# A change to a kernel

A Trainium2 kernel in raw Bass. Each change is traced through the code before it is run; then its result is given, and at the end why.

## The inputs

From the reference program:

~~~python
D_MODEL = 1024
BATCH = 1
SEQ = 128
DEPTH = 2
DEC_BATCH = 1
DEC_SEQ = 256
PAST_LEN = 128
GRID_W = 64
EPS = 1e-6
NEG_INF = -1e30
N_HEADS = 8
N_KV_HEADS = 2
GQA_GROUP = N_HEADS // N_KV_HEADS
HEAD_DIM = 64
ATTN_WIDTH = N_HEADS * HEAD_DIM
KV_WIDTH = N_KV_HEADS * HEAD_DIM
WINDOW = 128
BLOCK = 128
ROPE_THETA = 10000.0
SSD_HEADS = 8
SSD_HEADDIM = 64
SSD_WIDTH = SSD_HEADS * SSD_HEADDIM
SSD_GROUPS = 2
D_STATE = 64
BC_WIDTH = SSD_GROUPS * D_STATE
D_CONV = 5
CHUNK = 128
XBC_WIDTH = SSD_WIDTH + 2 * BC_WIDTH
MIX_WIDTH = ATTN_WIDTH + SSD_WIDTH
IN_WIDTH = ATTN_WIDTH + 2 * KV_WIDTH + XBC_WIDTH + SSD_WIDTH + 2 * SSD_HEADS
N_EXPERTS = 16
N_EXPERT_GROUPS = 4
EXPERTS_PER_GROUP = N_EXPERTS // N_EXPERT_GROUPS
TOP_K = 2
D_FF = 256
kernel_name = 'hybrid_diffusion_ssd_swa_moe_step'
~~~

The reference program's inputs, by name, type and shape:

~~~text
x_prompt: float32 [1, 128, 1024]
x_sample: float32 [1, 256, 1024]
cache_k: float32 [1, 2, 128, 2, 64]
cache_v: float32 [1, 2, 128, 2, 64]
state_ssm: float32 [1, 2, 2, 8, 64, 64]
c: float32 [1, 1024]
c_ctx: float32 [1024]
norm1_w: float32 [2, 1024]
norm2_w: float32 [2, 1024]
final_norm_w: float32 [1024]
w_ada: float32 [2, 1024, 6144]
b_ada: float32 [2, 6144]
w_in: float32 [2, 1024, 2064]
conv_w: float32 [2, 5, 768]
conv_b: float32 [2, 768]
attn_sink: float32 [2, 8]
dt_bias: float32 [2, 2, 8]
a_log: float32 [2, 2, 8]
d_skip: float32 [2, 8]
ssd_norm_w: float32 [2, 512]
w_out: float32 [2, 1024, 1024]
w_router: float32 [1024, 16]
router_bias: float32 [16]
w_gate: float32 [2, 16, 1024, 256]
w_up: float32 [2, 16, 1024, 256]
w_down: float32 [2, 16, 256, 1024]
~~~

## The kernel

This version passes the check below. Parts that the changes do not touch are left out, as marked.

~~~python
import concourse.bass as bass
from concourse import mybir
from contextlib import ExitStack
import numpy as np
P = 128
DM = 1024
KT = DM // P
DEPTH = 2
NT = 3
H = 8
HD = 64
KVH = 2
# ... lines 13 to 21 left out
E = 16
F = 256
CAP = 128
HALF = CAP // 2
FIXED = 4
# ... lines 27 to 31 left out
ADA_U, IN_U, OUT_U, MOE_U = 12, 4, 2, 24
# ... lines 33 to 52 left out
NB = len(BLOCKS)
# ... lines 54 to 62 left out
NEG = -1e30
SCALE = HD ** -0.5
def hybrid_step(nc, x_prompt, x_sample, cache_k, cache_v, state_ssm, c, c_ctx, norm1_w, norm2_w,
# ... lines 66 to 68 left out
    fp32, bf16, i32, u32 = mybir.dt.float32, mybir.dt.bfloat16, mybir.dt.int32, mybir.dt.uint32
# ... lines 70 to 73 left out
    with ctx:
        def sb(name, *shape):
            return ctx.enter_context(nc.sbuf_tensor(name, [P, *shape], fp32))
        def sem(name):
            return ctx.enter_context(nc.semaphore(name))
        ring = sb("ring", SLOTS, UNIT)
        x = sb("x", NT, DM)
        xn = sb("xn", NT, DM)
        mixed = xn
        acc = xn
        hT = sb("hT", KT, NT * P)
# ... lines 85 to 92 left out
        gate_at = ((xpad[:, 0:DM], xpad[:, DM:2 * DM]),
                   (xpad[:, 2 * DM:3 * DM], conv[:, :, :].rearrange("p m w -> p (m w)")[:, DM:2 * DM]))
        scT = conv[:, :, :].rearrange("p m w -> p (m w)")[:, 0:3 * 512].rearrange("p (n c) -> p n c", n=3)
        xs_tok = sb("xs_tok", NT, 512)
# ... lines 97 to 102 left out
        kz = xs_tok[:, :, :].rearrange("p t c -> p (t c)")[:, 0:2 * 4 * P].rearrange("p (a k c) -> p a k c", a=2, k=4)
        work = sb("work", 4, 512)
        xg = [ssd[:, i * DM:(i + 1) * DM] for i in range(3)] + [
# ... lines 106 to 111 stand in the diff
            "p (b t c) -> p b t c", b=4, t=NT)
        ident = sb("ident", P)
# ... lines 114 to 119 left out
        tok_id = ctx.enter_context(nc.sbuf_tensor("tok_id", [P, NT, 2], bf16))
        e_row = sb("e_row", E)
        idx = ctx.enter_context(nc.sbuf_tensor("idx", [P, E], u32))
        y_idx = ctx.enter_context(nc.sbuf_tensor("y_idx", [P, 2, NT], u32))
        rounds = ctx.enter_context(nc.sbuf_tensor("rounds", [P, DEPTH], i32))
        gw = sb("gw", 2, NT)
        wt = sb("wt", 2, NT)
# ... lines 127 to 136 left out
        modT = sb("modT", DEPTH, 48, 2)
        amod = sb("amod", 2 * DEPTH, KT, 2)
        wr = sb("wr", KT, E)
# ... lines 140 to 149 left out
        ss = sb("ss", 5, NT)
        rstd = sb("rstd", 5, NT)
# ... lines 152 to 171 left out
        ranks = qT[:, 2, :, :].rearrange("p a c -> p (a c)")
        count, count_key, rank = ranks[:, 0:E], ranks[:, 16:16 + E], ranks[:, 32:32 + RANKED]
        cap_row, base_row = ranks[:, 48:48 + E], ranks[:, 64:64 + E]
# ... lines 175 to 183 stand in the diff
        s_rows, s_x, s_small, s_state = sem("rows_landed"), sem("x_landed"), sem("small_landed"), sem("state_landed")
        s_snw, s_fnw = sem("snw_landed"), sem("fnw_landed")
        s_const = sem("consts_made")
        s_pool, s_dve = sem("pool_step"), sem("dve_step")
        s_zero, s_ctxs, s_order = sem("borders_zeroed"), sem("ctx_state_copied"), sem("expert_order_made")
        s_prmT, s_prm, s_cT, s_a = sem("prm_transposed"), sem("prm_copied"), sem("c_silu"), sem("a_made")
        s_ada, s_row, s_rowT, s_mod = (sem(n) for n in (
            "ada_mm", "ada_rows_copied", "ada_transposed", "mod_made"))
        s_ss, s_rstd, s_xn, s_tr, s_hA, s_hD = (sem(n) for n in (
# ... lines 193 to 206 left out
        s_sto, s_stoc, s_yoff, s_cdec, s_seg, s_dexp, s_scm, s_y = (sem(n) for n in (
            "state_out_transposed", "state_out_copied", "yoff_mm", "decay_rows", "seg_made", "decay_exp",
            "decay_scores", "y_mm"))
        s_brows = sem("bada_rows_landed")
        s_yv, s_gss, s_grs, s_ssd = (sem(n) for n in (
            "y_skip_made", "gated_sumsq", "gated_rstd", "ssd_done"))
        s_gt, s_gtc, s_gst = sem("gate_transposed"), sem("gate_cols_copied"), sem("gate_rows_stored")
        s_gate = [sem(f"gates_landed{w}") for w in range(2)]
# ... lines 215 to 221 stand in the diff
            "slot_tokens_made", "result_rows_made"))
        s_bt, s_btc, s_h = sem("h_transposed_back"), sem("h_rows_copied"), sem("h_rows_stored")
        gathered = [sem(f"gathered{i}") for i in range(4)]
        s_tx, s_xgc, s_gu, s_sil, s_hid, s_th, s_htc, s_dn, s_yc = (sem(n) for n in (
            "xg_transposed", "xgT_copied", "gate_up_mm", "silu_done", "hid_made", "hid_transposed",
            "hidT_copied", "down_mm", "y_copied"))
        y_stored = [sem(f"y_stored{i}") for i in range(2)]
        combined = [sem(f"results_gathered{i}") for i in range(NT)]
        RESULT_STEPS = 11
        s_rounds, o_pass, o_step, o_rows, o_add, o_c, o_pos, o_sel, o_c0 = (sem(n) for n in (
            "rounds_counted", "over_passed", "over_step", "over_rows", "over_added", "over_results", "over_positions", "over_column", "over_ids_copied"))
        o_oh, o_idm, o_idx, o_w, o_g, o_tx, o_xgc, o_gu, o_sil, o_hid, o_th, o_htc, o_dn, o_yc, o_yst = (
# ... lines 234 to 236 left out
        s_y_out, s_yst, s_out = sem("final_made"), sem("y_stored"), sem("stored")
        def slot(u):
            return ring[:, u % SLOTS, :].rearrange("p (k n) -> p k n", k=KT)
# ... lines 240 to 249 left out
        def grp(t):
            return min(t, 1)
# ... lines 252 to 254 left out
        router_psum = bank[7][:, 128:128 + NT * E]
        exp_rows = work[0:E, 0, 0:NT * P]
        PV_BANK = (5, 6, 5)
        ADA_BANK = 7
# ... lines 259 to 264 stand in the diff
        F0, F1, F2, F3, F4 = 100, 450, 550, 650, 1000
        rows = lambda w: w.rearrange("l (k p) -> (l k) p", p=P)
        by_row = lambda w: w.rearrange("(p k) f -> p (k f)", k=KT)
        done_rounds = {}
        def overflow(eng, l, step, start=None, stop=None, end=None):
# ... lines 270 to 285 left out
        def _(sp):
            def used(u):
                kind, n = ORDER[u]
                if kind == "ada":
                    return s_ada, n + 1
                if kind == "in":
# ... lines 292 to 298 stand in the diff
            def load(s, parts):
                for dst, src in parts:
                    sp.dma_start(dst, src).then_inc(landed[s], 16)
            def columns(u, w):
                v = w.rearrange("(k p) n -> p k n", p=P)
                if u >= SLOTS:
                    sp.wait_ge(*used(u - SLOTS))
# ... lines 306 to 322 left out
            for l in range(DEPTH):
# ... lines 324 to 343 left out
                sp.wait_ge(s_dn, NB * (l + 1))
                def again(e, q):
                    sp.wait_ge(o_dn, q + 1)
# ... lines 347 to 349 left out
                    sp.dma_start(ring[:, OVER_DN, 0:2 * DM].rearrange("p (f n) -> p f n", f=2),
                                 w_down[l, e].rearrange("(f p) n -> p f n", p=P)).then_inc(o_w, 16)
                def all_used(steps):
# ... lines 353 to 358 stand in the diff
                sp.dma_start(dst, xn[:, t, :]).then_inc(s_yst, 16)
            sp.wait_ge(s_yst, 16 * NT)
            sp.wait_ge(s_out, 16 * STORES * DEPTH)
        @block.gpsimd
        def _(pool):
            n = [0]
            def step(ins):
                n[0] += 1
                ins.then_inc(s_pool, 1)
                pool.wait_ge(s_pool, n[0])
# ... lines 369 to 400 left out
            for l in range(DEPTH):
# ... lines 402 to 453 left out
                for b in range(NB):
                    pool.wait_ge(s_idx, 2 * l + (1 if b < FIXED else 2))
                    if NB * l + b >= 4:
                        pool.wait_ge(s_tx, NB * l + b - 3)
                    pool.indirect_dma_start(
                        out=xg[b % 4], out_offset=None, in_=h_rows[:, :],
# ... lines 460 to 489 stand in the diff
            dma = act.dma_start
            act.sem_inc(s_yc, 2)
            for b in range(2):
                act.sem_inc(y_stored[b], 16)
            for dst, src in (
# ... lines 495 to 497 left out
                dma(dst, src).then_inc(s_rows, 16)
# ... lines 499 to 519 left out
            for dst, src in small:
                dma(dst, src).then_inc(s_small, 16)
# ... lines 522 to 549 stand in the diff
                act.wait_ge(s_gt, l + 1)
                act.activation(gate_cols[:, 0:n, :],
                               bank[ADA_BANK][0:2 * KT, 0:n * P].rearrange("r (n c) -> r n c", n=n),
                               ACT.Copy).then_inc(s_gtc, 1)
                act.wait_ge(s_gtc, l + 1)
                for g in range(2):
                    dma(gate_dram[k:k + n, g].rearrange("n b c -> b n c"), gate_cols[g::2, 0:n, :]).then_inc(s_gst, 16)
# ... lines 557 to 559 left out
                for w in range(2):
                    for g in range(2):
# ... lines 562 to 571 stand in the diff
                for t in range(NT):
                    act.wait_ge(s_q, NT * l + t + 1)
                    act.activation(qkv[:, t, 0:AW].rearrange("p (j a d) -> p a j d", a=2, d=HD),
                                   bank[t][:, :].rearrange("p (a j d) -> p a j d", a=2, d=HD),
                                   ACT.Copy).then_inc(s_qc, 1)
# ... lines 577 to 606 left out
                for t in range(NT):
                    nk = P if t == 0 else 3 * P
                    act.wait_ge(s_nm, NT * l + t + 1)
                    for h in range(H):
                        act.activation(probs[:, h, 0:nk], probs[:, h, 0:nk], ACT.Exp, scale=SCALE,
                                       bias=nm[:, t, h:h + 1], accum_out=rs[:, t, h:h + 1]).then_inc(s_exp, 1)
# ... lines 613 to 615 left out
                for i in range(4):
                    act.wait_ge(s_xtr, 5 * l + i + 1)
                    dst = xs_tok[:, i, :] if i < NT else b_tok[:, :, :].rearrange("p t c -> p (t c)")
# ... lines 619 to 644 left out
                for k in range(12):
# ... lines 646 to 648 left out
                    act.activation(work[:, k % 2, :], work[:, k % 2, :], ACT.Exp, scale=-1.0).then_inc(s_dexp, 1)
                    if k == 8:
                        ada_rows(l + 1)
                gates(l)
# ... lines 653 to 667 stand in the diff
                def silu(e, b):
                    act.wait_ge(s_gu, e + (NB * l + 1))
                    act.activation(sil[:, b, :], bank[b][:, 0:F], ACT.Silu).then_inc(s_sil, 1)
                def store(e, b, turn):
                    act.wait_ge(s_dn, e + (NB * l + 1))
                    act.wait_ge(y_stored[b], 16 * turn + (16 * (NB // 2) * l + 16))
                    for hf in range(2):
                        act.activation(y_rows[:, b, hf * 512:(hf + 1) * 512], bank[5 + hf][:, :],
                                       ACT.Copy).then_inc(s_yc, 1)
# ... lines 677 to 684 left out
                silu(NB - 1, 1)
                if l == DEPTH - 1:
# ... lines 687 to 699 stand in the diff
                    act.wait_ge(o_gu, q + 1)
                    act.activation(sil[:, 0, :], bank[0][:, 0:F], ACT.Silu).then_inc(o_sil, 1)
                    act.wait_ge(o_dn, q + 2)
                    for hf in range(2):
# ... lines 704 to 713 stand in the diff
            def step(ins):
                n[0] += 1
                ins.then_inc(s_dve, 1)
                dve.wait_ge(s_dve, n[0])
            dve.sem_inc(o_add, 1)
# ... lines 719 to 733 left out
            def modulation(i):
# ... lines 735 to 743 left out
                ins.then_inc(s_mod, 1)
                dve.wait_ge(s_mod, i + 1)
                if i == 0:
                    dve.wait_ge(s_prm, 1)
                for k in range(2 * DEPTH):
                    l, w = k // 2, k % 2
                    if a < 48 * l + 24 * w + 16 <= b:
                        dve.scalar_tensor_tensor(
# ... lines 752 to 776 stand in the diff
                for t in range(NT):
# ... lines 778 to 786 left out
                for m in range(XM):
                    dve.wait_ge(s_xbcc, XM * l + m + 1)
                    tap = lambda k: prm[:, 48 + 30 * l + 6 * k + m:49 + 30 * l + 6 * k + m]
                    bias = prm[:, 108 + 6 * l + m:109 + 6 * l + m]
# ... lines 791 to 813 left out
                def masked(t, h):
# ... lines 815 to 817 left out
                    dve.tensor_tensor_reduce(out=probs[:, h, 0:nk], in0=bank[(8 * t + h) % 3][:, 0:nk],
                                             in1=amask[:, m0:m0 + nk // P, :].rearrange("p a b -> p (a b)"),
                                             scale=1.0, scalar=2 * NEG, op0=ALU.add, op1=ALU.max,
# ... lines 821 to 877 left out
                def finish(t):
# ... lines 879 to 895 left out
                    for g in range(2):
                        zg = z[:, g * 256:(g + 1) * 256]
                        ins = dve.tensor_tensor_reduce(out=work[:, 2, g * 256:(g + 1) * 256], in0=zg, in1=zg, scale=1.0,
                                                       scalar=0.0, op0=ALU.mult, op1=ALU.add,
                                                       accum_out=gss[:, t, g:g + 1])
# ... lines 901 to 915 left out
                for kt in sorted(set(range(KT)) - set(MIX_ACT)):
# ... lines 917 to 932 stand in the diff
                dve.wait_ge(s_ret, l + 1)
                step(dve.tensor_scalar(R(0), router_psum, 1.0, None, ALU.add))
                step(dve.reciprocal(R(0), R(0)))
# ... lines 936 to 962 left out
                dve.tensor_tensor(R(5), R(3), R(2), ALU.add).then_inc(s_sel, 1)
# ... lines 964 to 967 left out
                                         op0=ALU.mult, op1=ALU.add)
# ... lines 969 to 975 stand in the diff
                    dve.tensor_tensor(onehot[:, e, :, :], rep(slots_f[:, :], NT), bc(rt[:, 1, :, e], CAP),
# ... lines 977 to 991 left out
                for b in range(FIXED, NB):
                    p, part = BLOCKS[b]
                    dve.wait_ge(s_idm, NB * l + b - 3)
                    w = CAP // len(part)
                    for i, k in enumerate(part):
                        last = dve.tensor_tensor(onehot[:, b % 4, :, i * w:(i + 1) * w], rep(slots_f[:, 0:w], NT),
# ... lines 998 to 1004 stand in the diff
                    step(dve.tensor_tensor(E3(R(6)), E3(R(1)), rep(base_row, NT), ALU.add))
                    for i, chosen in enumerate((3, 2)):
                        step(dve.tensor_tensor(R(5), R(chosen), R(0), ALU.mult))
                        dve.tensor_reduce(R(4)[:, 12 + 4 * i:12 + 4 * i + NT].unsqueeze(2), rt[:, 5, :, :],
                                          AX.X, ALU.add)
# ... lines 1010 to 1017 stand in the diff
                    dve.tensor_reduce(gw[:, 0, :].unsqueeze(2), rt[:, 6, :, :], AX.X, ALU.add)
                    step(dve.tensor_tensor(R(7), R(2), R(0), ALU.mult))
# ... lines 1020 to 1032 left out
                    for k in range(1, MORE):
                        step(dve.tensor_scalar(R(4)[:, 10:11], top, float(k * CAP), None, ALU.is_gt))
# ... lines 1035 to 1041 stand in the diff
                    for hf in range(2):
                        dve.tensor_copy(xgT[:, b, hf * 512:(hf + 1) * 512], bank[3 + hf][:, :]).then_inc(s_xgc, 1)
# ... lines 1044 to 1070 left out
                def again(e, q):
# ... lines 1072 to 1076 left out
                    dve.tensor_copy(R(4)[:, 16:17], bank[7][:, 64:65]).then_inc(o_c0, 1)
                    dve.wait_ge(o_c0, q + 1)
                    dve.tensor_tensor(idx[:, 0:1], R(4)[:, 16:17], bank[7][:, 65:66], ALU.add).then_inc(o_idx, 1)
                    dve.wait_ge(o_tx, q + 1)
                    dve.tensor_copy(xgT[:, 0, 0:512], bank[3][:, :])
                    dve.tensor_copy(xgT[:, 0, 512:1024], bank[4][:, :]).then_inc(o_xgc, 1)
                    dve.wait_ge(o_sil, q + 1)
                    dve.tensor_tensor(hid[:, 0, :], sil[:, 0, :], bank[0][:, F:2 * F], ALU.mult).then_inc(o_hid, 1)
# ... lines 1085 to 1125 stand in the diff
            pe.sem_inc(o_dn, 1)
            def arrived(u):
                pe.wait_ge(landed[u % SLOTS], 32 * (u // SLOTS + 1))
            pe.wait_ge(s_const, 1)
            pe.wait_ge(s_rows, 16 * 6)
            tr(bank[0][:, 0:120], prm_rows[0:120, :], ident[0:120, 0:120]).then_inc(s_prmT, 1)
# ... lines 1132 to 1149 left out
            def ada_columns(i):
                n = 2 * (ADA_CUT[i] - (0, *ADA_CUT)[i])
                pe.wait_ge(s_row, i + 1)
                for blk in range(ADA_BLK):
# ... lines 1154 to 1170 stand in the diff
                    last = tr(bank[ADA_BANK][0:2 * KT, k * P:(k + 1) * P],
                              modT[:, ll, 24 * w + 16:24 * w + 24, :].rearrange("p b g -> p (b g)"), ident[:, :])
# ... lines 1173 to 1175 left out
            tr(bank[1][:, 0:96], bada_rows[0:96, :], ident[0:96, 0:96]).then_inc(s_prmT, 1)
            ada(ADA_CUT[0])
            pe.wait_ge(s_iota, 2)
# ... lines 1179 to 1188 stand in the diff
                arrived(u + 1)
                if l == 0:
# ... lines 1191 to 1224 left out
                for t in range(NT):
# ... lines 1226 to 1231 left out
                    src = qkv[:, 0, 0:512] if t == 0 else rot[:, t - 1, 0:512]
# ... lines 1233 to 1382 left out
                for kt in range(KT):
# ... lines 1384 to 1387 left out
                    for t in range(NT):
                        last = tr(bank[MIX_BANK[kt]][:, t * P:(t + 1) * P], mixed[:, t, kt * P:(kt + 1) * P],
                                  ident[:, :])
# ... lines 1391 to 1418 stand in the diff
                mm(pos[:, E:2 * E], ones_b, chosen_b[:, 0, :], start=False, stop=False)
                for a in range(NT - 1):
                    last = mm(pos[:, 2 * E:3 * E], ones_b, chosen_b[:, a, :], start=False, stop=a == NT - 2)
                for a in range(NT):
                    last = mm(bank[7][:, 96:96 + E], ones_b, chosen_b[:, a, :], start=a == 0, stop=a == NT - 1)
# ... lines 1424 to 1430 stand in the diff
                    pe.wait_ge(s_oh, NB * l + e + 1)
                    slot_tokens(e % 4, e, s_idm)
# ... lines 1433 to 1538 left out
~~~

## The check

Each version is built for the chip and then run in the instruction-level simulator with its race detector on. The run must end, and the outputs must be finite and agree with the reference within bounds. A version can fail by a data race, a semaphore race, a deadlock, NaN or inf, wrong values, a read of memory that it has not written, or a refusal by the build. The simulator fills memory that was never written with NaN and refuses most reads of bytes that still belong to an earlier tile.

## Change 1, to the kernel above

~~~diff
--- before.py
+++ after.py
@@ -106,6 +106,7 @@
             rot[:, :, :].rearrange("p a c -> p (a c)")[:, 0:DM]]
         xgT = work[:, :, :].rearrange("p (b a) c -> p b (a c)", b=2)
         fnw = xgT[:, 1, :]
+        first_y = (xg[3], xgT[:, 0, :], xs_tok[:, :, :].rearrange("p t c -> p (t c)")[:, 0:DM])
         sil, hid, hidT = (xs_tok[:, i, :].rearrange("p (b c) -> p b c", b=2) for i in range(3))
         y_rows = qkv[:, :, :].rearrange("p t c -> p (t c)")[:, 0:2 * DM].rearrange("p (b c) -> p b c", b=2)
         onehot = conv[:, :, :].rearrange("p m w -> p (m w)")[:, 0:4 * NT * P // 2].bitcast(bf16).rearrange(
@@ -175,9 +176,12 @@
         order = ranks[:, 96:96 + RANKED].bitcast(i32)
         perm = ranks[:, 112:112 + RANKED * RANKED].rearrange("p (r e) -> p r e", r=RANKED)
         perm_tmp = ranks[:, 256:256 + RANKED * RANKED].rearrange("p (r e) -> p r e", r=RANKED)
+        over_wt = ranks[:, 440:440 + 2 * NT].rearrange("p (i t) -> p i t", i=2)
+        over_idx = ranks[:, 448:448 + 2 * NT].bitcast(u32).rearrange("p (i t) -> p i t", i=2)
         ranked_pos = ranks[:, 400:400 + NT * RANKED].rearrange("p (t r) -> p t r", t=NT)
         h_rows = nc.dram_tensor("h_rows", [NT * P, DM], fp32)
-        y_exp = nc.dram_tensor("y_exp", [E * CAP, DM], fp32)
+        y_exp = nc.dram_tensor("y_exp", [NB * CAP, DM], fp32)
+        y_over = nc.dram_tensor("y_over", [E * CAP, DM], fp32)
         gate_dram = nc.dram_tensor("gate_rows", [2 * DEPTH, 2, KT, P], fp32)
         bank = [ctx.enter_context(nc.psum_tensor(f"bank{i}", [P, 512], fp32)) for i in range(8)]
         landed = [sem(f"landed{i}") for i in range(SLOTS)]
@@ -215,7 +219,7 @@
         s_mt, s_mA, s_mD, s_o, s_oc, s_x1 = (sem(n) for n in (
             "mixed_transposed", "mixT_by_act", "mixT_by_dve", "out_mm", "out_gated", "x_updated"))
         s_r, s_re, s_ret = sem("router_mm"), sem("router_exp"), sem("router_exp_transposed")
-        s_w1, s_fin, s_xa, s_x2 = (sem(n) for n in ("second_weighted", "moe_gated", "moe_added", "x_complete"))
+        s_w1, s_fin, s_xa = (sem(n) for n in ("second_weighted", "moe_gated", "moe_added"))
         o_gated = sem("over_gated")
         s_iota, s_sel, s_pos, s_oh, s_idm, s_idx, s_yidx = (sem(n) for n in (
             "iotas_made", "experts_chosen", "positions_mm", "onehot_made", "ids_mm",
@@ -259,6 +263,9 @@
         MIX_BANK = (5, 6, 7, 1, 2, 0, 3, 4)
         MIX_ACT = (0, 1, 2, 3, 5)
         g_psum = lambda g: bank[5][:, 96:96 + NT * P] if g else bank[6][:, 0:NT * P]
+        NORM_BANK = (((3, 4), (5, 6), (7, 3)), ((6, 7), (0, 1), (6, 7)))
+        BACK_BANK = ((3, 4), (5, 0), (1, 6))
+        ROUTER_BANK = 2
         STORES = 2 + 4
         onesP = one[:, 0:1].broadcast_to([P, P])
         ones_b = one_b[:, 0:1].broadcast_to([P, P])
@@ -292,7 +299,8 @@
                     l, j = divmod(n, IN_U)
                     return ((s_q, NT * (l + 1)), (s_xbc, XM * l + 2), (s_xbc, XM * (l + 1)), (s_z, NT * (l + 1)))[j]
                 if kind == "out":
-                    return s_o, 3 * n + 3
+                    l, j = divmod(n, OUT_U)
+                    return s_o, 2 * NT * l + 5 + j
                 l, j = divmod(n, MOE_U)
                 pair, k = divmod(j, 3)
                 return (s_gu, NB * l + GU_BLOCK[2 * pair + k] + 1) if k < 2 else (s_dn, NB * l + DN_BLOCK[pair] + 1)
@@ -353,6 +361,8 @@
                     sp.wait_ge(o_dn, steps + 1)
                     sp.sem_inc(o_pass, 1)
                 overflow(sp, l, again, end=all_used)
+                if l + 1 < DEPTH:
+                    sp.wait_ge(combined[NT - 1], 32 * (l + 1))
             for t in range(NT):
                 sp.wait_ge(s_y_out, t + 1)
                 dst = y_prompt[0] if t == 0 else y_sample[0, (t - 1) * P:t * P, :]
@@ -460,30 +470,31 @@
                         in_offset=bass.IndirectOffsetOnAxis(ap=idx[:, b:b + 1], axis=0)
                     ).then_inc(gathered[b % 4], 16)
                 pool.wait_ge(s_tx, NB * (l + 1))
+                def result(dst, src, rows_of):
+                    return pool.indirect_dma_start(
+                        out=dst, out_offset=None, in_=src[:, :],
+                        in_offset=bass.IndirectOffsetOnAxis(ap=rows_of, axis=0))
                 def gather_again(e, q):
                     pool.wait_ge(o_idx, q + 1)
                     pool.sem_inc(o_pass, 1)
                     pool.indirect_dma_start(
                         out=xg[0], out_offset=None, in_=h_rows[:, :],
                         in_offset=bass.IndirectOffsetOnAxis(ap=idx[:, 0:1], axis=0)).then_inc(o_g, 16)
-                for b in range(2):
-                    pool.wait_ge(y_stored[b], 16 * (NB // 2) * (l + 1) + 16)
-                pool.wait_ge(s_yidx, l + 1)
-                def result(dst, i, t, blocks):
-                    return pool.indirect_dma_start(
-                        out=dst, out_offset=None, in_=y_exp[0:blocks * CAP, :],
-                        in_offset=bass.IndirectOffsetOnAxis(ap=y_idx[:, i, t:t + 1], axis=0))
-                for t in range(NT):
-                    result(xg[t], 0, t, NB).then_inc(combined[t], 16)
-                    result(acc[:, t, :], 1, t, NB).then_inc(combined[t], 16)
                 def gather_results(k):
                     pool.wait_ge(o_yst, 16 * E * k + 16 * E)
                     pool.wait_ge(o_rows, k + 1)
                     for j in range(2 * NT):
                         pool.wait_ge(o_add, 2 * NT * k + j + 1)
                         pool.sem_inc(o_pass, 1)
-                        result(xg[0], j % 2, j // 2, E).then_inc(o_c, 16)
+                        result(xg[0], y_over, over_idx[:, j % 2, j // 2:j // 2 + 1]).then_inc(o_c, 16)
+                    pool.wait_ge(o_add, 2 * NT * (k + 1) + 1)
                 overflow(pool, l, gather_again, stop=gather_results)
+                pool.wait_ge(s_yidx, l + 1)
+                for b in range(2):
+                    pool.wait_ge(y_stored[b], 16 * (NB // 2) * (l + 1) + 16)
+                for t in range(NT):
+                    result(first_y[t], y_exp, y_idx[:, 0, t:t + 1]).then_inc(combined[t], 16)
+                    result(acc[:, t, :], y_exp, y_idx[:, 1, t:t + 1]).then_inc(combined[t], 16)
             norm_rstd(2 * DEPTH)
         @block.scalar
         def _(act):
@@ -522,28 +533,27 @@
             def ada_rows(i):
                 act.wait_ge(s_ada, ADA_CUT[i])
                 act.activation(ada_part, bank[ADA_BANK][:, :], ACT.Copy).then_inc(s_row, 1)
-            def sumsq(k):
+            def sumsq(k, t):
                 l = (k - 1) // 2
-                if k == 0:
+                if k % 2:
+                    act.wait_ge(s_x1, 2 * NT * l + 2 * t + 2)
+                    act.wait_ge(s_mt, KT * (l + 1))
+                elif k:
+                    act.wait_ge(s_xa, NT * l + t + 1)
+                else:
                     act.wait_ge(s_x, 32)
-                for t in range(NT):
-                    if k % 2:
-                        act.wait_ge(s_x1, 6 * l + 4 + t)
-                        act.wait_ge(s_mt, KT * (l + 1))
-                    elif k:
-                        act.wait_ge(s_x2, NT * (k // 2 - 1) + t + 1)
-                    act.activation(xn[:, t, :], x[:, t, :], ACT.Square,
-                                   accum_out=ss[:, k, t:t + 1]).then_inc(s_ss, 1)
-            def modulated(k):
+                act.activation(xn[:, t, :], x[:, t, :], ACT.Square,
+                               accum_out=ss[:, k, t:t + 1]).then_inc(s_ss, 1)
+            def modulated(k, t):
                 l, w = k // 2, k % 2
                 act.wait_ge(s_amod, k + 1)
-                for kt in range(0, KT, 2):
-                    act.wait_ge(s_tr, KT * k + kt + 1)
-                    for g, (a, b) in enumerate(((0, P), (P, 3 * P))):
-                        last = act.activation(hT[:, kt, a:b], bank[kt][:, a:b], ACT.Identity,
-                                              bias=modT[:, l, 24 * w + kt, g:g + 1],
-                                              scale=amod[:, k, kt, g:g + 1])
-                    last.then_inc(s_hA, 1)
+                act.wait_ge(s_tr, 2 * NT * k + 2 * t + 1)
+                for kt in range(KT // 2):
+                    last = act.activation(hT[:, kt, t * P:(t + 1) * P],
+                                          bank[NORM_BANK[w][t][0]][:, kt * P:(kt + 1) * P], ACT.Identity,
+                                          bias=modT[:, l, 24 * w + kt, grp(t):grp(t) + 1],
+                                          scale=amod[:, k, kt, grp(t):grp(t) + 1])
+                last.then_inc(s_hA, 1)
             def gates(l):
                 n = len(GATES[l])
                 k = 2 * DEPTH - 1 if l else 0
@@ -562,10 +572,12 @@
                         dma(gate_at[w][g], gate_dram[2 * l + w, g].rearrange("b c -> (b c)").partition_broadcast(P)
                             ).then_inc(s_gate[w], 16)
             for l in range(DEPTH):
-                sumsq(2 * l)
                 if l == 0:
+                    for t in range(NT):
+                        sumsq(0, t)
                     ada_rows(0)
-                modulated(2 * l)
+                    for t in range(NT):
+                        modulated(0, t)
                 if l == 0:
                     act.wait_ge(s_small, 16 * SMALL)
                     act.activation(vec[:, :, 16:32], vec[:, :, 16:32], ACT.Exp).then_inc(s_a, 1)
@@ -653,15 +665,19 @@
                 for kt in MIX_ACT:
                     act.wait_ge(s_mt, KT * l + kt + 1)
                     act.activation(hT[:, kt, :], bank[MIX_BANK[kt]][:, 0:3 * P], ACT.Copy).then_inc(s_mA, 1)
-                sumsq(2 * l + 1)
-                modulated(2 * l + 1)
+                sumsq(2 * l + 1, 0)
+                for t in range(NT):
+                    if t:
+                        modulated(2 * l + 1, t - 1)
+                        sumsq(2 * l + 1, t)
+                modulated(2 * l + 1, NT - 1)
                 act.wait_ge(s_r, l + 1)
-                act.activation(exp_rows, bank[0][0:E, 0:NT * P], ACT.Exp, scale=-1.0).then_inc(s_re, 1)
+                act.activation(exp_rows, bank[ROUTER_BANK][0:E, 0:NT * P], ACT.Exp, scale=-1.0).then_inc(s_re, 1)
                 for t in range(NT):
                     for hf in range(2):
                         act.wait_ge(s_bt, 6 * l + 2 * t + hf + 1)
                         act.activation(xn[:, t, :].rearrange("p (k q) -> p k q", k=KT)[:, :, hf * HALF:(hf + 1) * HALF],
-                                       bank[1 + 2 * t + hf][:, :].rearrange("p (q k) -> p k q", k=KT),
+                                       bank[BACK_BANK[t][hf]][:, :].rearrange("p (q k) -> p k q", k=KT),
                                        ACT.Copy).then_inc(s_btc, 1)
                     act.wait_ge(s_btc, 6 * l + 2 * t + 2)
                     dma(h_rows[t * P:(t + 1) * P, :], xn[:, t, :]).then_inc(s_h, 16)
@@ -687,13 +703,8 @@
                     dma(fnw, final_norm_w.partition_broadcast(P)).then_inc(s_fnw, 16)
                 store(NB - 2, 0, NB // 2 - 1)
                 store(NB - 1, 1, NB // 2 - 1)
-                act.wait_ge(s_yidx, l + 1)
-                for t in range(NT):
-                    act.wait_ge(combined[t], 32 * (l + 1))
-                    act.activation(acc[:, t, :], acc[:, t, :], ACT.Copy, scale=wt[:, 1, t:t + 1]).then_inc(s_w1, 1)
                 def results_read(k):
-                    for t in range(NT):
-                        act.wait_ge(combined[t], 32 * (l + 1))
+                    act.wait_ge(y_stored[0], 16 * (NB // 2) * (l + 1) + 16)
                     act.wait_ge(o_add, 2 * NT * k + 1)
                     act.sem_inc(o_pass, 1)
                 def again(e, q):
@@ -704,10 +715,23 @@
                         act.activation(y_rows[:, 0, hf * 512:(hf + 1) * 512], bank[5 + hf][:, :],
                                        ACT.Copy).then_inc(o_yc, 1)
                     act.wait_ge(o_yc, 2 * q + 2)
-                    dma(y_exp[bass.ds(e * CAP, CAP), :], y_rows[:, 0, :]).then_inc(o_yst, 16)
+                    dma(y_over[bass.ds(e * CAP, CAP), :], y_rows[:, 0, :]).then_inc(o_yst, 16)
                     act.wait_ge(o_yst, 16 * q + 16)
                 overflow(act, l, again, start=results_read)
-            sumsq(2 * DEPTH)
+                def weighted(t):
+                    act.wait_ge(combined[t], 32 * (l + 1))
+                    act.activation(acc[:, t, :], acc[:, t, :], ACT.Copy, scale=wt[:, 1, t:t + 1]).then_inc(s_w1, 1)
+                k = 2 * (l + 1)
+                act.wait_ge(s_yidx, l + 1)
+                weighted(0)
+                for t in range(NT):
+                    if t + 1 < NT:
+                        weighted(t + 1)
+                    sumsq(k, t)
+                    if t and l + 1 < DEPTH:
+                        modulated(k, t - 1)
+                if l + 1 < DEPTH:
+                    modulated(k, NT - 1)
         @block.vector
         def _(dve):
             n = [0]
@@ -752,25 +776,26 @@
                             out=amod[:, k, :, :], in0=modT[:, l, 24 * w + 8:24 * w + 16, :], scalar=1.0,
                             in1=bc(prm[:, 16 * w + 8 * l:16 * w + 8 * l + 8], 2), op0=ALU.add, op1=ALU.mult
                         ).then_inc(s_amod, 1)
-            def normed(k):
-                for t in range(NT):
-                    dve.wait_ge(s_rstd, NT * k + t + 1)
-                    dve.tensor_scalar(xn[:, t, :], x[:, t, :], rstd[:, k, t:t + 1], None,
-                                      ALU.mult).then_inc(s_xn, 1)
-            def modulated(k):
+            def normed(k, t):
+                dve.wait_ge(s_rstd, NT * k + t + 1)
+                dve.tensor_scalar(xn[:, t, :], x[:, t, :], rstd[:, k, t:t + 1], None, ALU.mult).then_inc(s_xn, 1)
+            def modulated(k, t):
                 l, w = k // 2, k % 2
                 dve.wait_ge(s_amod, k + 1)
-                for kt in range(1, KT, 2):
-                    dve.wait_ge(s_tr, KT * k + kt + 1)
-                    for g, (a, b) in enumerate(((0, P), (P, 3 * P))):
-                        last = dve.tensor_scalar(hT[:, kt, a:b], bank[kt][:, a:b], amod[:, k, kt, g:g + 1],
-                                                 modT[:, l, 24 * w + kt, g:g + 1], ALU.mult, ALU.add)
-                    last.then_inc(s_hD, 1)
+                dve.wait_ge(s_tr, 2 * NT * k + 2 * t + 2)
+                for kt in range(KT // 2, KT):
+                    last = dve.tensor_scalar(hT[:, kt, t * P:(t + 1) * P],
+                                             bank[NORM_BANK[w][t][1]][:, kt % 4 * P:(kt % 4 + 1) * P],
+                                             amod[:, k, kt, grp(t):grp(t) + 1],
+                                             modT[:, l, 24 * w + kt, grp(t):grp(t) + 1], ALU.mult, ALU.add)
+                last.then_inc(s_hD, 1)
             for l in range(DEPTH):
-                normed(2 * l)
                 if l == 0:
+                    for t in range(NT):
+                        normed(0, t)
                     modulation(0)
-                modulated(2 * l)
+                    for t in range(NT):
+                        modulated(0, t)
                 if l == 0:
                     dve.wait_ge(s_a, 1)
                     step(dve.tensor_scalar(vec[:, :, 16:32], vec[:, :, 16:32], -1.0, None, ALU.mult))
@@ -917,16 +942,21 @@
                     dve.wait_ge(s_mt, KT * l + kt + 1)
                     dve.tensor_copy(hT[:, kt, :], bank[MIX_BANK[kt]][:, 0:3 * P]).then_inc(s_mD, 1)
                 dve.wait_ge(s_gate[0], 32 * (l + 1))
-                for k in range(6):
-                    hf, t = k // 3, k % 3
-                    dve.wait_ge(s_o, 6 * l + k + 1)
-                    dve.tensor_tensor(work[:, k % 4, :], bank[k][:, :],
-                                      gate_at[0][grp(t)][:, hf * 512:(hf + 1) * 512], ALU.mult).then_inc(s_oc, 1)
-                    dve.wait_ge(s_oc, 6 * l + k + 1)
-                    xx = x[:, t, hf * 512:(hf + 1) * 512]
-                    dve.tensor_tensor(xx, xx, work[:, k % 4, :], ALU.add).then_inc(s_x1, 1)
-                normed(2 * l + 1)
-                modulated(2 * l + 1)
+                def gated(t):
+                    for hf in range(2):
+                        k = 2 * t + hf
+                        dve.wait_ge(s_o, 6 * l + k + 1)
+                        dve.tensor_tensor(work[:, k % 4, :], bank[k][:, :],
+                                          gate_at[0][grp(t)][:, hf * 512:(hf + 1) * 512], ALU.mult).then_inc(s_oc, 1)
+                        dve.wait_ge(s_oc, 6 * l + k + 1)
+                        xx = x[:, t, hf * 512:(hf + 1) * 512]
+                        dve.tensor_tensor(xx, xx, work[:, k % 4, :], ALU.add).then_inc(s_x1, 1)
+                for t in range(NT):
+                    gated(t)
+                    if t:
+                        modulated(2 * l + 1, t - 1)
+                    normed(2 * l + 1, t)
+                modulated(2 * l + 1, NT - 1)
                 R = lambda i: rt[:, i, :, :].rearrange("p t e -> p (t e)")
                 G4 = lambda v: v.rearrange("p (a j) -> p a j", j=4)
                 E3 = lambda v: v.rearrange("p (t e) -> p t e", e=E)
@@ -969,7 +999,7 @@
                 step(dve.tensor_tensor(R(1), bank[7][:, 0:NT * E], R(5), ALU.mult))
                 def slot_tokens(a, b):
                     dve.wait_ge(s_idm, NB * l + b)
-                    v = bank[0 if a else 7][:, 64:64 + 2 * NB].rearrange("p (e i) -> p e i", i=2)
+                    v = bank[ROUTER_BANK if a else 7][:, 64:64 + 2 * NB].rearrange("p (e i) -> p e i", i=2)
                     step(dve.tensor_copy(R(4)[:, 16 + a:16 + b], v[:, a:b, 0]))
                     dve.tensor_tensor(idx[:, a:b], R(4)[:, 16 + a:16 + b], v[:, a:b, 1], ALU.add).then_inc(s_idx, 1)
                 for e in range(FIXED):
@@ -998,7 +1028,7 @@
                                                  bc(ranked_pos[:, :, RANK_AT[p][k]], w), ALU.is_equal)
                     last.then_inc(s_oh, 1)
                 slot_tokens(FIXED, NB)
-                def result_rows(step):
+                def result_rows(step, idx_of, wt_of):
                     dve.tensor_tensor(E3(R(0)), E3(R(1)), rep(cap_row, NT), ALU.is_le)
                     step(dve.tensor_scalar(R(6), R(1), 1.0, None, ALU.is_ge))
                     step(dve.tensor_tensor(R(0), R(0), R(6), ALU.mult))
@@ -1010,8 +1040,8 @@
                         step(dve.tensor_tensor(R(7), R(5), R(6), ALU.mult))
                         step(dve.tensor_reduce(R(4)[:, 4 * i:4 * i + NT].unsqueeze(2), rt[:, 7, :, :],
                                                AX.X, ALU.add))
-                        dve.tensor_tensor(wt[:, i, :], gw[:, i, :], R(4)[:, 12 + 4 * i:12 + 4 * i + NT], ALU.mult)
-                        step(dve.tensor_copy(y_idx[:, i, :], R(4)[:, 4 * i:4 * i + NT]))
+                        dve.tensor_tensor(wt_of[:, i, :], gw[:, i, :], R(4)[:, 12 + 4 * i:12 + 4 * i + NT], ALU.mult)
+                        step(dve.tensor_copy(idx_of[:, i, :], R(4)[:, 4 * i:4 * i + NT]))
                 top = R(4)[:, 8:9]
                 def combination():
                     step(dve.tensor_tensor(R(6), R(3), R(0), ALU.mult))
@@ -1035,7 +1065,7 @@
                         step(dve.tensor_tensor(R(4)[:, 9:10], R(4)[:, 9:10], R(4)[:, 10:11], ALU.add))
                     dve.tensor_copy(rounds[:, l:l + 1], R(4)[:, 9:10]).then_inc(s_rounds, 1)
                     dve.wait_ge(s_rounds, l + 1)
-                    result_rows(step)
+                    result_rows(step, y_idx, wt)
                     dve.sem_inc(s_yidx, 1)
                 def copy_rows(e, b):
                     dve.wait_ge(s_tx, e + (NB * l + 1))
@@ -1085,41 +1115,60 @@
                     dve.wait_ge(o_th, q + 1)
                     dve.tensor_copy(hidT[:, 0, :], bank[2][:, 0:F]).then_inc(o_htc, 1)
                 dve.wait_ge(s_gate[1], 32 * (l + 1))
-                for t in range(NT):
-                    a = acc[:, t, :]
-                    dve.wait_ge(s_w1, NT * l + t + 1)
-                    dve.wait_ge(combined[t], 32 * (l + 1))
-                    step(dve.scalar_tensor_tensor(out=a, in0=xg[t], scalar=wt[:, 0, t:t + 1], in1=a,
-                                                  op0=ALU.mult, op1=ALU.add))
-                    dve.tensor_tensor(a, a, gate_at[1][grp(t)], ALU.mult).then_inc(s_fin, 1)
-                    dve.wait_ge(s_fin, NT * l + t + 1)
-                    dve.tensor_tensor(x[:, t, :], x[:, t, :], a, ALU.add).then_inc(s_xa, 1)
-                dve.wait_ge(s_xa, NT * (l + 1))
                 def add_results(k):
                     n = [0]
                     def round_step(ins):
                         n[0] += 1
                         ins.then_inc(o_step, 1)
                         dve.wait_ge(o_step, k * RESULT_STEPS + n[0])
-                    result_rows(round_step)
+                    result_rows(round_step, over_idx, over_wt)
                     assert n[0] == RESULT_STEPS
                     dve.sem_inc(o_rows, 1)
                     for j in range(2 * NT):
                         t, i = j // 2, j % 2
                         dve.wait_ge(o_c, 16 * 2 * NT * k + 16 * (j + 1))
-                        dve.scalar_tensor_tensor(out=acc[:, t, :], in0=xg[0], scalar=wt[:, i, t:t + 1],
+                        dve.scalar_tensor_tensor(out=acc[:, t, :], in0=xg[0], scalar=over_wt[:, i, t:t + 1],
                                                  in1=gate_at[1][grp(t)], op0=ALU.mult, op1=ALU.mult).then_inc(o_gated, 1)
                         dve.wait_ge(o_gated, 2 * NT * k + j + 1)
                         dve.tensor_tensor(x[:, t, :], x[:, t, :], acc[:, t, :], ALU.add).then_inc(o_add, 1)
                         dve.wait_ge(o_add, 2 * NT * k + j + 2)
                     dve.sem_inc(o_pass, 1)
                 overflow(dve, l, again, start=next_round, stop=add_results)
-                dve.sem_inc(s_x2, NT)
-            dve.wait_ge(s_fnw, 16)
-            for t in range(NT):
-                dve.wait_ge(s_rstd, 2 * DEPTH * NT + t + 1)
-                dve.scalar_tensor_tensor(out=xn[:, t, :], in0=x[:, t, :], scalar=rstd[:, 2 * DEPTH, t:t + 1],
-                                         in1=fnw, op0=ALU.mult, op1=ALU.mult).then_inc(s_y_out, 1)
+                def weighted(t):
+                    a = acc[:, t, :]
+                    dve.wait_ge(s_w1, NT * l + t + 1)
+                    dve.wait_ge(combined[t], 32 * (l + 1))
+                    step(dve.scalar_tensor_tensor(out=a, in0=first_y[t], scalar=wt[:, 0, t:t + 1], in1=a,
+                                                  op0=ALU.mult, op1=ALU.add))
+                def gated_result(t):
+                    a = acc[:, t, :]
+                    dve.tensor_tensor(a, a, gate_at[1][grp(t)], ALU.mult).then_inc(s_fin, 1)
+                def added(t):
+                    dve.wait_ge(s_fin, NT * l + t + 1)
+                    dve.tensor_tensor(x[:, t, :], x[:, t, :], acc[:, t, :], ALU.add).then_inc(s_xa, 1)
+                def final(t):
+                    dve.wait_ge(s_rstd, 2 * DEPTH * NT + t + 1)
+                    dve.scalar_tensor_tensor(out=xn[:, t, :], in0=x[:, t, :], scalar=rstd[:, 2 * DEPTH, t:t + 1],
+                                             in1=fnw, op0=ALU.mult, op1=ALU.mult).then_inc(s_y_out, 1)
+                k = 2 * (l + 1)
+                if l == DEPTH - 1:
+                    dve.wait_ge(s_fnw, 16)
+                weighted(0)
+                gated_result(0)
+                added(0)
+                for t in range(NT):
+                    if t + 1 < NT:
+                        weighted(t + 1)
+                    if l == DEPTH - 1:
+                        final(t)
+                    else:
+                        normed(k, t)
+                    if t + 1 < NT:
+                        gated_result(t + 1)
+                    if l < DEPTH - 1:
+                        modulated(k, t)
+                    if t + 1 < NT:
+                        added(t + 1)
         @block.tensor
         def _(pe):
             mm, tr = pe.matmul, pe.transpose
@@ -1154,17 +1203,23 @@
                     last = mm(bank[ADA_BANK][:, n * blk:n * (blk + 1)], ada_part[:, blk * P:(blk + 1) * P],
                               fold[:, 0:n], start=True, stop=True)
                 last.then_inc(s_rowT, 1)
-            def norm_transposes(k):
-                for t in range(NT):
-                    pe.wait_ge(s_xn, NT * k + t + 1)
-                for kt in range(KT):
-                    if k % 2 == 0 and kt == ADA_BANK:
-                        pe.wait_ge(s_mod, k // 2 + 1)
-                    for t in range(NT):
-                        last = tr(bank[kt][:, t * P:(t + 1) * P], xn[:, t, kt * P:(kt + 1) * P], ident[:, :])
+            def norm_ready(k, t):
+                pe.wait_ge(s_hA, NT * k + t + 1)
+                pe.wait_ge(s_hD, NT * k + t + 1)
+            def norm_transposes(k, t):
+                if k == 0 and t == 2:
+                    pe.wait_ge(s_mod, 1)
+                if k % 2 and t == 1:
+                    pe.wait_ge(s_oc, 2 * NT * (k // 2) + 2)
+                if t == 2:
+                    norm_ready(k, 0)
+                pe.wait_ge(s_xn, NT * k + t + 1)
+                for hf in range(2):
+                    for j in range(4):
+                        kt = 4 * hf + j
+                        last = tr(bank[NORM_BANK[k % 2][t][hf]][:, j * P:(j + 1) * P], xn[:, t, kt * P:(kt + 1) * P],
+                                  ident[:, :])
                     last.then_inc(s_tr, 1)
-                pe.wait_ge(s_hA, 4 * (k + 1))
-                pe.wait_ge(s_hD, 4 * (k + 1))
             def gate_rows(l):
                 pe.wait_ge(s_mod, l + 2)
                 for k, (ll, w) in enumerate(GATES[l]):
@@ -1179,10 +1234,13 @@
             ada_columns(0)
             for l in range(DEPTH):
                 u = IN_AT[l]
-                norm_transposes(2 * l)
                 tok = lambda kt, t: hT[:, kt, t * P:(t + 1) * P]
+                norm_transposes(2 * l, 0)
                 arrived(u)
                 for t in range(NT):
+                    if t + 1 < NT:
+                        norm_transposes(2 * l, t + 1)
+                    norm_ready(2 * l, t)
                     for kt in range(KT):
                         last = mm(bank[t][:, :], tok(kt, t), slot(u)[:, kt, :], start=kt == 0, stop=kt == KT - 1)
                     last.then_inc(s_q, 1)
@@ -1391,28 +1449,47 @@
                     last.then_inc(s_mt, 1)
                 pe.wait_ge(s_mA, len(MIX_ACT) * (l + 1))
                 pe.wait_ge(s_mD, (KT - len(MIX_ACT)) * (l + 1))
-                for hf in range(2):
-                    arrived(u + hf)
-                    for t in range(NT):
+                k = 2 * l + 1
+                def projected(t):
+                    for hf in range(2):
+                        if t == 0:
+                            arrived(u + hf)
                         for kt in range(KT):
-                            last = mm(bank[3 * hf + t][:, :], tok(kt, t), slot(u + hf)[:, kt, :],
+                            last = mm(bank[2 * t + hf][:, :], tok(kt, t), slot(u + hf)[:, kt, :],
                                       start=kt == 0, stop=kt == KT - 1)
                         last.then_inc(s_o, 1)
-                norm_transposes(2 * l + 1)
-                for kt in range(KT):
-                    last = mm(bank[0][0:E, 0:NT * P], wr[:, kt, :], hT[:, kt, :], start=kt == 0, stop=kt == KT - 1)
-                last.then_inc(s_r, 1)
-                for t in range(NT):
-                    if t == 1:
-                        pe.wait_ge(s_re, l + 1)
-                        for tt in range(NT):
-                            last = tr(router_psum[:, tt * E:(tt + 1) * E], exp_rows[:, tt * P:(tt + 1) * P],
-                                      ident[0:E, 0:E])
-                        last.then_inc(s_ret, 1)
+                def routed(t):
+                    norm_ready(k, t)
+                    if t == 0:
+                        pe.wait_ge(s_oc, 2 * NT * l + ROUTER_BANK + 1)
+                    for kt in range(KT):
+                        last = mm(bank[ROUTER_BANK][0:E, t * P:(t + 1) * P], wr[:, kt, :], tok(kt, t),
+                                  start=kt == 0, stop=kt == KT - 1)
+                    if t == NT - 1:
+                        last.then_inc(s_r, 1)
+                def back(t):
+                    if t < 2:
+                        pe.wait_ge(s_oc, 2 * NT * l + max(v for v in BACK_BANK[t]) + 1)
                     for hf in range(2):
                         for j in range(4):
-                            last = tr(bank[1 + 2 * t + hf][:, j * P:(j + 1) * P], tok(4 * hf + j, t), ident[:, :])
+                            last = tr(bank[BACK_BANK[t][hf]][:, j * P:(j + 1) * P], tok(4 * hf + j, t), ident[:, :])
                         last.then_inc(s_bt, 1)
+                projected(0)
+                projected(1)
+                norm_transposes(k, 0)
+                projected(2)
+                norm_transposes(k, 1)
+                routed(0)
+                routed(1)
+                back(0)
+                norm_transposes(k, 2)
+                routed(2)
+                back(1)
+                pe.wait_ge(s_re, l + 1)
+                for t in range(NT):
+                    last = tr(router_psum[:, t * E:(t + 1) * E], exp_rows[:, t * P:(t + 1) * P], ident[0:E, 0:E])
+                last.then_inc(s_ret, 1)
+                back(2)
                 pe.wait_ge(s_sel, l + 1)
                 pos = bank[7][:, 0:NT * E]
                 mm(pos, tri_b[:, :], chosen_b[:, :, :].rearrange("p t e -> p (t e)"), start=True, stop=False)
@@ -1424,7 +1501,7 @@
                 last.then_inc(s_pos, 1)
                 def slot_tokens(b, e, done):
                     for t in range(NT):
-                        last = mm(bank[7 if e < FIXED else 0][:, 64 + 2 * e:66 + 2 * e], onehot[:, b, t, :], tok_id[:, t, :],
+                        last = mm(bank[7 if e < FIXED else ROUTER_BANK][:, 64 + 2 * e:66 + 2 * e], onehot[:, b, t, :], tok_id[:, t, :],
                                   start=t == 0, stop=t == NT - 1)
                     last.then_inc(done, 1)
                 for e in range(NB):
~~~

### Trace

1. The diff, hunk by hunk.
 - `first_y` places three result tiles in `rot`, `work[0:2]` and the first 1024 columns of `xs_tok`.
 - `over_wt`, `over_idx` take `ranks[440:446]` and `ranks[448:454]`. `y_exp` shrinks to NB*CAP rows, and `y_over` is a new DRAM tensor.
 - `s_x2` goes. `NORM_BANK`, `BACK_BANK`, `ROUTER_BANK` are new, and the "out" release count changes.
 - SP waits on `combined[2]` between layers.
 - Pool runs the overflow before the first result gathers.
 - ACT and DVE: `sumsq`, `normed`, `modulated` go per tile, and `weighted` moves after the overflow.
 - PE: per-tile norm transposes, projection, router and back transposes. Late slot tokens move from bank 0 to bank 2.

2. Do the per-tile counts agree? `norm_transposes(k, t)` increments `s_tr` twice, for hf 0 and 1. ACT waits for `2 * NT * k + 2 * t + 1` and DVE for one more. For k=0, t=0 that is 1 and 2; for k=1, t=1, 9 and 10; for k=3, t=2, 23 and 24, the total of 4 norms times 6. `s_hA` and `s_hD` gain one per tile, and `norm_ready` asks `NT * k + t + 1`: 1 for the first, 12 for the last. They match.

3. "out" release: `projected` runs t outside, hf inside, so `s_o` in layer l counts 6l+2t+hf+1. Unit j is last read at t=2: 6l+5+j, exactly `2 * NT * l + 5 + j`. DVE's `k = 2 * t + hf` uses the same numbering for `bank[k]`, and `s_x1` reaches 6l+2t+2 after tile t, as `sumsq` asks.

4. PSUM banks, even k. Transposes use 3,4 then 5,6 then 7,3; the q matmul uses banks 0, 1, 2. Bank 3 is taken again at t=2, and `if t == 2: norm_ready(k, 0)` closes its reader. Bank 7 at k=0 has `pe.wait_ge(s_mod, 1)`. At k=2 the explicit `s_mod` wait is gone. Could modulation still be reading bank 7? `gate_rows(0)` waits `s_mod` for 2, and later layer-0 uses of bank 7 lead through DVE to `s_xn`. Closed.

5. PSUM banks, odd k. Tile 0 takes 6,7, last used for mixing, after the `s_mA` and `s_mD` waits. Tile 1 takes 0,1 after `s_oc` reaches 6l+2, which frees both. Tile 2 takes 6,7 after `norm_ready(k, 0)`. The router takes bank 2 after `s_oc` 6l+3. `back(0)` takes 3,4 after 6l+5; `back(1)` takes 5,0 after 6l+6, and bank 0's norm reader is closed by `routed(1)`. `back(2)` takes 1 and 6: bank 1 by `norm_ready(k, 1)`, bank 6 by `norm_ready(k, 2)` inside `routed(2)`. Router transposes in bank 7 come after the same wait. No same-bank overlap is left, which matters because the Trainium skill on PSUM says colliding accesses of two engines to one bank and quadrant raise an error rather than stall.

6. Three router groups share bank 2: does a later `start` destroy an earlier tile? Each group of eight matmuls ends before the next begins. The Trainium skill's PSUM page says the starting matmul clears bits, not data, over the bank; finished columns stand.

7. Slot tokens in bank 2: PE writes them after `s_re`, so ACT's read of the logits is over. Hidden transposes later use bank 2. They need `hid` from DVE, and DVE runs `slot_tokens(FIXED, NB)` earlier in its program, with `step` on the first read and `s_idx` on the second. The transpose needs `s_hid` from a later DVE instruction on an in-order queue. Closed.

8. Does the odd norm deadlock? PE: projected 0, 1, transposes 0, projected 2, transposes 1. DVE: gated 0, normed 0, gated 1, modulated 0, normed 1, gated 2, modulated 1, normed 2, modulated 2. ACT: sumsq 0, modulated 0, sumsq 1, modulated 1, sumsq 2, modulated 2. Transposes 0 need only xn tile 0; gated 2 needs projected 2, which PE issues before waiting for xn tile 1. `routed(1)` needs modulated 1, after gated 2; transposes 2 need normed 2, after it. This runs out, provided `norm_rstd` serves tiles singly. Its body is left out; the per-tile `s_rstd` waits fit that.

9. hT: `modulated(1, 0)` writes columns 0..127 while `projected(2)` reads 256..383, disjoint. Tile 2 is rewritten only after `s_tr` from transposes issued behind `projected(2)`; the Trainium skill's TensorE page has matmuls start and complete in program order.

10. Layer end. DVE: weighted 0, gate, add 0; weighted 1, normed 0, gate 1, modulated 0, add 1; weighted 2, normed 1, and so on. ACT: weighted 0, weighted 1, sumsq 0, weighted 2, sumsq 1, modulated 0. `sumsq(1)` waits for `s_xa` 2, which DVE reaches after `modulated(2, 0)`; that needs `s_tr` 13 and 14, and PE needs only xn tile 0. No cycle. `l = (k - 1) // 2` gives 0 at k=2 and 1 at k=4, matching `NT * l + t + 1`. `xn` is also `acc`: sumsq overwrites tile t only after its add.

11. Are the `first_y` tiles free when gathered into? Pool has waited `s_tx` for all blocks, so `xg[3]` is read. Both `y_stored` waits follow `s_dn` of every block, hence the readers of `xgT[:, 0]`, `sil` and `hid`. After overflow rounds, `o_add` at `2 * NT * (k + 1) + 1` closes `acc` and the rest; o_add starts at 1 and gains 6 a round, so 7 then 13. `fnw` is `xgT[:, 1]`, disjoint from `first_y[1]`.

12. Can layer 1 overwrite `first_y` too early? DVE's weighted 2 precedes normed 1, and PE issues transposes 1 before the first q matmul, so projection consumers follow. SP's early loads are partly left out; nothing printed targets these regions.

13. Overflow storage: `over_idx` ends at 454, past `ranked_pos` if RANKED is 12 (256-112=144), which ends at 436. The qT row width is left out, though it already exceeds 384. `y_idx` and `wt` survive the rounds. `y_over` rows are all stored before gathering by `16 * E * k + 16 * E`, and `o_rows` covers the indices. ACT's `results_read` now waits `y_stored[0]`, which frees `y_rows[:, 0]`; layer 1's stores to `y_exp` follow ACT's waits on all three `combined`.

14. SP's wait on `combined[2]` comes after its own overflow part, and the gathers need no later weight load, so it is met. No printed line uses `s_x2` any more.

15. Nothing found fails. The riskiest new access is the gather into `first_y`, closed by the `y_stored` waits and, against the projection consumers of layer 1, by the order of weighted 2 before normed 1. The residual doubt lies in left-out lines: `norm_rstd`, SP's early loads and the width of qT. The forecast is a pass.

Verdict before the run: it passes the check (chance of passing: 77 in 100).

### Result

The version passed the check. It also gave the right result on a Trainium2 chip.

## Why change 1 passed

A near version failed with a data race:

~~~text
PsumBankConflict: PSUM bank conflict (core 0): Activation READ(bank3) and the earlier DVE READ(bank3) both use PSUM bank 3, partitions 0-31, and nothing orders them: the earlier instruction is DVE instruction #20 and engine Activation is only synchronized with DVE instructions through #18.
[cut]
~~~

From that version to this one (the hunks that bear on the fault; 3 others are left out):

~~~diff
--- before.py
+++ after.py
@@ -547,8 +548,8 @@
                 l, w = k // 2, k % 2
                 act.wait_ge(s_amod, k + 1)
-                for kt in range(0, KT, 2):
-                    act.wait_ge(s_tr, 2 * NT * k + 2 * t + kt // 4 + 1)
+                act.wait_ge(s_tr, 2 * NT * k + 2 * t + 1)
+                for kt in range(KT // 2):
                     last = act.activation(hT[:, kt, t * P:(t + 1) * P],
-                                          bank[NORM_BANK[w][t][kt // 4]][:, kt % 4 * P:(kt % 4 + 1) * P], ACT.Identity,
+                                          bank[NORM_BANK[w][t][0]][:, kt * P:(kt + 1) * P], ACT.Identity,
                                           bias=modT[:, l, 24 * w + kt, grp(t):grp(t) + 1],
                                           scale=amod[:, k, kt, grp(t):grp(t) + 1])
@@ -782,8 +783,8 @@
                 l, w = k // 2, k % 2
                 dve.wait_ge(s_amod, k + 1)
-                for kt in range(1, KT, 2):
-                    dve.wait_ge(s_tr, 2 * NT * k + 2 * t + kt // 4 + 1)
+                dve.wait_ge(s_tr, 2 * NT * k + 2 * t + 2)
+                for kt in range(KT // 2, KT):
                     last = dve.tensor_scalar(hT[:, kt, t * P:(t + 1) * P],
-                                             bank[NORM_BANK[w][t][kt // 4]][:, kt % 4 * P:(kt % 4 + 1) * P],
+                                             bank[NORM_BANK[w][t][1]][:, kt % 4 * P:(kt % 4 + 1) * P],
                                              amod[:, k, kt, grp(t):grp(t) + 1],
                                              modT[:, l, 24 * w + kt, grp(t):grp(t) + 1], ALU.mult, ALU.add)
~~~

The easiest place to break was the per-tile `modulated`. Packing four transposed 128-column blocks into one bank means ACT and DVE work on the same pair of banks. In the old kernel each `bank[kt]` had one reader: ACT took even `kt`, DVE odd.

The near version kept that even/odd split over packed banks. With `NORM_BANK[0][0]` = (3, 4), as in the version that passed (the near version's table is not printed), bank 3 holds `kt` 0 to 3, so ACT reads 0 and 2 while DVE reads 1 and 3; both wait for the same `s_tr` value and nothing orders them against each other. The message reports exactly that kind of pair, Activation READ and DVE READ on bank 3; that it is tile 0 is likely, not named.

Here ACT runs `range(KT // 2)` on `NORM_BANK[w][t][0]` and DVE runs `range(KT // 2, KT)` on `NORM_BANK[w][t][1]`, so each bank has one reader per tile. Bank 3 passes from ACT (tile 0) to DVE (tile 2) through `if t == 2: norm_ready(k, 0)`, PE's transposes and then `s_tr`.

The deciding rule is in the Trainium skill's PSUM page and in the message: two engines may not access one bank and quadrant at once, reads against reads included.

The trace in hindsight. The forecast was right. Steps 4 and 5 decided the bank question: they followed reuse of each bank and its release, including the bank 3 handover by `norm_ready(k, 0)`. They never set ACT's half against DVE's half within one tile, which is the split that the near version got wrong; "No same-bank overlap is left" is true but was not shown for that pair.



Steps 4 (where `gate_rows` is called), 8 (`norm_rstd`), 12 (SP's early loads) and 13 (RANKED, the width of `qT`) rested on left-out lines. The pass settles those doubts for the runs made; how many overflow rounds they exercised is not shown.

To carry over. When several transposed blocks are repacked into one PSUM bank, check which engines evacuate each bank: a split by block parity that gave one reader per bank before can put two unordered readers on one bank, and reads alone conflict.
